# A change to a kernel

A Trainium2 kernel in Tile. Each change is traced through the code before it is run; then its result is given, and at the end why.

## The inputs

From the reference program:

~~~python
D_MODEL = 1024
BATCH = 1
SEQ = 1024
DEPTH = 2
DEC_BATCH = 8
DEC_SEQ = 4
PAST_LEN = 8192
PAGE_SIZE = 128
N_A_LAYERS = DEPTH // 2
N_B_LAYERS = DEPTH - N_A_LAYERS
GROUP_SIZE = 16
N_GROUPS = D_MODEL // GROUP_SIZE
STATE_N = 64
HEAD_DIM = 64
N_HEADS = D_MODEL // HEAD_DIM
N_KV_HEADS = 4
Q_PER_KV = N_HEADS // N_KV_HEADS
WINDOW = 128
D_FF = 4 * D_MODEL
EPS = 1e-6
DT_MIN = 1e-3
DT_MAX = 1e-1
F32 = jnp.float32
kernel_name = "yoco_s5_swa_sink_decoder_step"
_drawn_inputs = setup_inputs
def setup_inputs(seed: int = 0) -> dict:
    key = jax.random.key(seed)
    ks = jax.random.split(key, 32)
    def nrm(k, shape, scale):
        return jax.random.normal(k, shape, F32) * scale
    n_idx = jnp.arange(STATE_N, dtype=F32)
    a_shape = (N_A_LAYERS, N_GROUPS, STATE_N)
    return {
        "x_prompt": nrm(ks[0], (BATCH, SEQ, D_MODEL), 1.0),
        "x_sample": nrm(ks[1], (DEC_BATCH, DEC_SEQ, D_MODEL), 1.0),
        "state_ssm_re": nrm(ks[2], (N_A_LAYERS, DEC_BATCH, N_GROUPS, STATE_N), 0.5),
        "state_ssm_im": nrm(ks[3], (N_A_LAYERS, DEC_BATCH, N_GROUPS, STATE_N), 0.5),
        "cache_k": nrm(ks[4], (DEC_BATCH, WINDOW, N_KV_HEADS, HEAD_DIM), 1.0),
        "cache_v": nrm(ks[5], (DEC_BATCH, WINDOW, N_KV_HEADS, HEAD_DIM), 1.0),
        "norm_mix": 1.0 + nrm(ks[6], (DEPTH, D_MODEL), 0.02),
        "norm_ffn": 1.0 + nrm(ks[7], (DEPTH, D_MODEL), 0.02),
        "ssm_a_re": -0.5 + nrm(ks[8], a_shape, 0.01),
        "ssm_a_im": math.pi * n_idx + nrm(ks[9], a_shape, 0.01),
        "ssm_log_dt": jax.random.uniform(ks[10], (N_A_LAYERS, N_GROUPS), F32,
                                         minval=math.log(DT_MIN), maxval=math.log(DT_MAX)),
        "ssm_b_re": nrm(ks[11], (N_A_LAYERS, N_GROUPS, STATE_N, GROUP_SIZE), (2 * GROUP_SIZE) ** -0.5),
        "ssm_b_im": nrm(ks[12], (N_A_LAYERS, N_GROUPS, STATE_N, GROUP_SIZE), (2 * GROUP_SIZE) ** -0.5),
        "ssm_c_re": nrm(ks[13], (N_A_LAYERS, N_GROUPS, GROUP_SIZE, STATE_N), (2 * STATE_N) ** -0.5),
        "ssm_c_im": nrm(ks[14], (N_A_LAYERS, N_GROUPS, GROUP_SIZE, STATE_N), (2 * STATE_N) ** -0.5),
        "ssm_d": nrm(ks[15], (N_A_LAYERS, D_MODEL), 0.5),
        "ssm_w_glu": nrm(ks[16], (N_A_LAYERS, D_MODEL, 2 * D_MODEL), D_MODEL ** -0.5),
        "kv_norm": 1.0 + nrm(ks[17], (D_MODEL,), 0.02),
        "w_kv": nrm(ks[18], (D_MODEL, 2 * N_KV_HEADS * HEAD_DIM), D_MODEL ** -0.5),
        "k_norm": 1.0 + nrm(ks[19], (HEAD_DIM,), 0.02),
        "w_q": nrm(ks[20], (N_B_LAYERS, D_MODEL, N_HEADS * HEAD_DIM), D_MODEL ** -0.5),
        "q_norm": 1.0 + nrm(ks[21], (N_B_LAYERS, HEAD_DIM), 0.02),
        "attn_sinks": nrm(ks[22], (N_B_LAYERS, N_HEADS), 0.5),
        "w_o": nrm(ks[23], (N_B_LAYERS, N_HEADS * HEAD_DIM, D_MODEL), (N_HEADS * HEAD_DIM) ** -0.5),
        "w_up": nrm(ks[24], (DEPTH, D_MODEL, D_FF), D_MODEL ** -0.5),
        "w_down": nrm(ks[25], (DEPTH, D_FF, D_MODEL), D_FF ** -0.5),
    }
def setup_inputs(seed=0):
    import zlib
    import numpy as np
    out = dict(_drawn_inputs(seed))
    spreads = {}
    factors = {'ssm_a_re': 14.255, 'kv_norm': 2.865, 'k_norm': 2.827, 'q_norm': 8.0, 'attn_sinks': 8.0}
    for name, (base, spread) in spreads.items():
        noise = np.random.default_rng([zlib.crc32(name.encode()), seed]).standard_normal(out[name].shape)
        drawn = base * np.exp(spread * noise) if base else spread * noise
        out[name] = __import__('jax').numpy.asarray(drawn.astype(out[name].dtype))
    for name, factor in factors.items():
        out[name] = (out[name] * factor).astype(out[name].dtype)
    return out
~~~

## The kernel

This version passes the check below. Parts that the changes do not touch are left out, as marked.

~~~python
import math
from contextlib import ExitStack
import numpy as np
from concourse import mybir
import concourse.bass as bass
F=mybir.dt.float32; R=mybir.dt.float32r; I32=mybir.dt.int32
AF=mybir.ActivationFunctionType; OP=mybir.AluOpType
P=128; D=1024; NT=1056; NB=352; NH=528; KT=8; DFF=4096; EPS=1e-6
G=64; LC=8; NCH=128
SLOT=2176
TOK=[128*j for j in range(8)]+[NT-P]
NEG=-1e30
# ... lines 13 to 39 left out
    return dict(cst=c,nd=nd,ns=ns,sel=sel)
class Core:
    def __init__(self, ctx, tc, I, consts):
# ... lines 43 to 59 left out
        self.ex=g.tile([P,1216],F,name="ex"); self.ex2=g.tile([P,256],F,name="ex2")
# ... lines 61 to 70 left out
        self.rtok=self.sm(9)
        self.wi=0; self.wfree=None
    def psum(self, **tags):
        self.pools.close()
        self.pp={t:self.pools.enter_context(self.tc.tile_pool(name="ps_"+t,bufs=n,space=bass.MemoryType.PSUM,reuse_waits="tile")) for t,n in tags.items()}
# ... lines 76 to 79 left out
    def slot(self, i, dt=F, shape=(P,SLOT)):
        return self.g.tile(list(shape),dt,name=f"S{i}",tag=f"S{i}")
    def wt(self, i, dt=F, shape=(P,1024)):
        return self.g.tile(list(shape),dt,name=f"W{i}",tag=f"W{i}")
# ... lines 84 to 87 left out
        self.rbc=self.rt[:,0:NT]; self.tqa=self.rt[:,NT:2464]
# ... lines 89 to 91 left out
    def load(self, i, ap, kt, m):
        t=self.wt(i,F,(P,kt,m))
        self.nc.sync.dma_start(t,ap)
        return t
    def split(self, i, raw, gam=None, eng=None):
        nc=self.nc; kt,m=raw.shape[1],raw.shape[2]
        hi=self.wt(3+i,R,(P,kt,m)); lo=self.wt(6+i,R,(P,kt,m))
# ... lines 99 to 107 left out
    def prep(self, jobs):
        raws={}; ws={}; wid={}; lru=[0,1,2]
        at={}
        for i,j in enumerate(jobs):
            if j.get('w') is None: continue
            c=j.get('wid',lru[0]); lru.remove(c); lru.append(c); wid[i]=c
            at.setdefault(i-j.get('la',3),[]).append((0,i))
            at.setdefault(i-j.get('sa',2),[]).append((1,i))
        def loads(k):
            for o,i in at.get(k,[]):
                if o==0: raws[i]=self.load(wid[i],*jobs[i]['w'])
        def splits(k):
            for o,i in at.get(k,[]):
                if o==1: ws[i]=self.split(wid[i],raws.pop(i),jobs[i].get('gam'),jobs[i].get('eng'))
        return jobs,ws,loads,splits
    def run(self, st):
        jobs,ws,loads,splits=st
        prev=None
        for i,j in enumerate(jobs):
            loads(i)
            if 'pre' in j: j['pre']()
            if prev is not None: prev()
            if 'mid' in j: j['mid']()
            splits(i)
            prev=j['mm'](ws.pop(i,None))
        if prev is not None: prev()
    def acc_tile(self):
        return [self.bank("acc") for _ in range(3)]
    late=()
    def mm_tile(self, ps, hi, lo, c0, X, start=True, stop=True, mid=None, kts=None, K=None):
        nc=self.nc; K=K or len(X)
        for k in (kts if kts is not None else range(K)):
            if self.late and k: self.late.pop(0)()
            if len(self.late)>4: self.late.pop(0)()
            if mid is not None: mid(k)
            x=X[k]
            for part,w in ((0,hi),(1,hi),(0,lo)):
                wk=w[:,k,c0:c0+P]
                for nb in range(3):
                    nc.tensor.matmul(ps[nb][:,:NB],wk,x[:,part,nb*NB:(nb+1)*NB],
                        start=start and k==0 and part==0 and w is hi, stop=stop and k==K-1 and w is lo)
    def mm_last(self, ps, hi, lo, c0, X):
        for nb in range(3):
            for k,x in enumerate(X):
                if self.late and k: self.late.pop(0)()
                for part,w in ((0,hi),(1,hi),(0,lo)):
                    self.nc.tensor.matmul(ps[nb][:,:NB],w[:,k,c0:c0+P],x[:,part,nb*NB:(nb+1)*NB],start=k==0 and part==0 and w is hi,stop=k==len(X)-1 and w is lo)
    def nb(self,ap,i): return ap[:,i*NB:(i+1)*NB]
# ... lines 156 to 161 left out
    def xpart(self, x, t, gam, p, eng=None):
        nc=self.nc
        if gam is None:
            if p==0: nc.scalar.copy(t[:,0,:],x)
            else: (eng or nc.vector).tensor_tensor(t[:,1,:],x,t[:,0,:].bitcast(F),op=OP.subtract)
        else:
            if p==0: nc.scalar.mul(t[:,0,:],x,gam)
            else: nc.vector.scalar_tensor_tensor(t[:,1,:],x,gam,t[:,0,:].bitcast(F),op0=OP.mult,op1=OP.subtract)
    def xsq(self, x, first, tmp=None):
        nc=self.nc; tmp=self.sqx if tmp is None else tmp
        if first: nc.scalar.square(self.acc,x)
        else:
            nc.scalar.square(tmp,x)
            nc.vector.tensor_tensor(self.acc,self.acc,tmp,op=OP.add)
    def rms_tok(self):
        nc=self.nc
        ps=self.bank()
        for j in range(9):
            nc.tensor.matmul(ps[:,j:j+1],self.acc[:,TOK[j]:TOK[j]+P],self.ones,start=True,stop=True)
        r=self.rtok
        nc.vector.tensor_scalar(r,ps[:,:9],1.0/D,EPS,op0=OP.mult,op1=OP.add)
        nc.gpsimd.tensor_tensor(r,r,self.mhalf[:,:9],op=OP.pow)
        return r
    def bcast_tok(self, r, dst):
        nc=self.nc
        for j0,n in ((0,4),(4,4),(8,1)):
            ps=self.bank()
            for j in range(j0,j0+n):
                nc.tensor.transpose(ps[:,(j-j0)*P:(j-j0+1)*P],r[:,j:j+1].to_broadcast([P,P]),self.ident)
            if n>1: nc.scalar.copy(dst[:,j0*P:(j0+n)*P],ps)
            else: nc.scalar.copy(dst[:,1024:1056],ps[:,96:128])
    def mlp(self, w_up, w_down, X, H, final, first_mid=None):
        nc=self.nc; jobs=[]; kr=3 if first_mid else 1
        hs={}; first=[]
        free=list(H)
        def up(i):
            def mm(w):
                ps=self.acc_tile()
                def mid(k):
                    if i==0 and first_mid: first_mid(k)
                    if i==1 and k==kr: self.rms_tok()
                    if i==1 and k==kr+3: self.bcast_tok(self.rtok,self.rbc)
                self.mm_tile(ps,w[0],w[1],0,X,mid=mid)
                def evac():
                    c=free.pop(0); s=self.hl(c); hs[i]=(c,s)
                    for nb in range(3):
                        sl=slice(nb*NB,(nb+1)*NB)
                        t=self.tmp(); q=self.tmp()
                        nc.vector.scalar_tensor_tensor(t,ps[nb][:,:NB],0.0,self.rbc[:,sl],op0=OP.max,op1=OP.mult)
                        nc.scalar.square(s[:,0,sl],t)
                        nc.gpsimd.tensor_tensor(q,t,t,op=OP.mult)
                        nc.vector.tensor_tensor(s[:,1,sl],q,s[:,0,sl].bitcast(F),op=OP.subtract)
                if i==0:
                    first.append(evac); return None
                if i==1: first.pop()()
                return evac
            return dict(w=(w_up[:,i*P:(i+1)*P].rearrange("(k p) m -> p k m",p=P),8,P),mm=mm)
        def down(e,mp):
            def mm(w):
                Hs=[hs[4*e+k][1] for k in range(4)]
                pss=[self.acc_tile(),self.acc_tile()]
                def ev(j):
                    m=2*mp+j
                    for nb in range(3):
                        xn=self.nb(self.x[m],nb)
                        nc.vector.tensor_tensor(xn,xn,pss[j][nb][:,:NB],op=OP.add)
                    if e==7: final(m)
                if e==7 and mp==0:
                    for j in range(2): self.mm_tile(pss[j],w[0],w[1],j*P,Hs,kts=range(3))
                    for j in range(2): self.mm_tile(pss[j],w[0],w[1],j*P,Hs,kts=range(3,4))
                    ev(0)
                else:
                    self.mm_tile(pss[0],w[0],w[1],0,Hs)
                    ev(0)
                    (self.mm_last if e==7 and mp==3 else self.mm_tile)(pss[1],w[0],w[1],P,Hs)
                if mp==3:
                    for k in range(4): free.append(hs.pop(4*e+k)[0])
                return lambda: ev(1)
            return dict(w=(w_down[e*512:(e+1)*512,mp*256:(mp+1)*256].rearrange("(k p) m -> p k m",p=P),4,256),mm=mm)
        for e in range(8):
            for i in range(4*e+(1 if e else 0),min(4*e+5,32)): jobs.append(up(i))
            for mp in range(4): jobs.append(down(e,mp))
        return jobs
    def s_ops(self, gam, xd):
        nc=self.nc; V=nc.vector; A=nc.scalar; mult,add,sub=OP.mult,OP.add,OP.subtract
        op=[{} for _ in range(4)]; Z=lambda:None
        lo=lambda m: self.x[m][:,0:NH]; up=lambda m: self.x[m][:,NH:NT]
        d=self.ex[:,0:NH]; g1=self.ex[:,NH:2*NH]
# ... lines 250 to 302 stand in the diff
        EV=(7,9,0,2); OD=(1,3,5,4)
        def load(p):
# ... lines 305 to 315 stand in the diff
            if n=='1': src=a11
            if n=='2': src=a12
            if n=='4': src=a22
            if n=='5': src=Z.s[0]
            if n=='6': src=Z.s[1]; V.tensor_tensor(src,a11,Z.s[0],op=OP.subtract)
            if n=='7': src=Z.s[2]; V.tensor_tensor(src,a21,a11,op=OP.subtract)
            if n=='3': src=Z.s[3]; V.tensor_tensor(src,a12,Z.s[1],op=OP.add)
            A.copy(w[:,0],src)
            V.tensor_tensor(w[:,1],src,w[:,0].bitcast(F),op=OP.subtract)
            sets[p,n]=w
        def prod(p,n,js,bank,start,stop,mid=None):
            w=sets[p,n]
            for j in js:
                if mid: mid(j)
                o=op[j][n]
                for part,q in ((0,0),(1,0),(0,1)):
                    for h in range(2):
                        T.matmul(bank[:,h,0:264],w[:,q,j,:],o[:,part,264*h:264*h+264],start=start and j==js[0] and part==0 and q==0,stop=stop and j==js[-1] and q==1,skip_group_check=True)
        v2=lambda ap: ap.rearrange("p (h n) -> p h n",h=2)
        ns=[0,0]
        def tot(a,bank):
            s=self.tqa[:,NH*(ns[0]%2):NH*(ns[0]%2)+NH]; ns[0]+=1
            V.tensor_tensor(v2(s),v2(a),bank[:,:,0:264],op=OP.add); return s
        def emit(s,p,i,h):
            V.scalar_tensor_tensor(s,s,0.0,self.rbc[:,NH*h:NH*h+NH],op0=OP.max,op1=OP.mult)
# ... lines 341 to 346 stand in the diff
            def slot(n):
                def mm(_):
                    if n=='1':
                        b['A']=self.pp["A"].tile([P,2,512],F,name="b_A",tag="b_A")
                        prod(p,'1',range(4),b['A'],True,True)
                        return lambda: A.copy(v2(c1),b['A'][:,:,0:264])
                    if n=='2':
                        prod(p,'2',range(4),q('2'),True,True)
                        return lambda: emit(tot(c1,b['2']),p,0,0)
                    if n=='2a': prod(p,'2',range(3),q('2'),True,True)
                    if n=='2b':
# ... lines 358 to 403 stand in the diff
            return [dict(mm=slot(n),mid=mid(i)) for i,n in enumerate(ORD)]
        hs={}
        def hload(e):
            hs[e]=[self.hl(i) for i in (OD if e%2 else EV)]
            for k in range(4): nc.sync.dma_start(hs[e][k][:,1,:].bitcast(F),hd[4*e+k])
        def xload(m):
            self.x[m]=self.g.tile([P,NT],F,name=f"x{m}",tag=f"x{m}"); nc.sync.dma_start(self.x[m],xd[m])
        def hsplit(e,k):
            t=hs[e][k]; r=t[:,1,:].bitcast(F)
            A.copy(t[:,0,:],r); V.tensor_tensor(t[:,1,:],r,t[:,0,:].bitcast(F),op=OP.subtract)
# ... lines 414 to 419 stand in the diff
                        xn=self.nb(self.x[m],nb)
                        V.tensor_tensor(xn,xn,pss[j][nb][:,:NB],op=OP.add)
                    if e==7: final(m)
                self.mm_tile(pss[0],w[0],w[1],0,hs[e])
                ev(0)
                (self.mm_last if e==7 and mp==3 else self.mm_tile)(pss[1],w[0],w[1],P,hs[e])
# ... lines 426 to 441 stand in the diff
        S=self.Ss=[self.slot(i) for i in range(13)]; W=[self.wt(i) for i in range(9)]; X=self.x; ident=self.ident
        mult,add,sub=OP.mult,OP.add,OP.subtract
        x_t=[s[:,0:2048].rearrange("p (r d) -> p r d",r=2) for s in S[9:13]]
        def pc(t,a,n): return t[:,a:a+n]
        v3=lambda ap,g: ap.rearrange("p (g n) -> p g n",g=g)
        E_=[pc(S[i],0,1024).rearrange("p (c g k) -> p c g k",c=2,g=4) for i in (0,1)]
        U_=[v3(pc(S[i],1024,1152),8) for i in (0,1)]
        PT_=[v3(pc(S[i],0,1024),8) for i in (2,3)]
# ... lines 450 to 454 left out
        zs=v3(pc(S[7],1024,512),4)
# ... lines 456 to 467 left out
        ex=self.ex
        ap9=pc(ex,0,576).rearrange("p (c g t) -> p c g t",c=2,g=32)
        Shi=pc(ex,576,512).rearrange("p (c b g) -> p c b g",c=2,b=8)
        Hf=pc(ex,1088,64).rearrange("p (c g) -> p c g",c=2)
        rho8=pc(ex,1152,32); rp=pc(ex,1184,8); Dg=pc(ex,1192,8); ssq=pc(ex,1200,9)
# ... lines 473 to 527 left out
        are=pc(pr,0,32); aim=pc(pr,32,32); ldt=pc(pr,64,32); dt=pc(pr,96,32)
# ... lines 529 to 533 left out
        pg=self.bank()
        T.matmul(pg,self.selg,g2,start=True,stop=True)
        MAG=12582912.0
        def vexp(dst,src,n,t):
            k=t[:,0:n]; r=t[:,n:2*n]; q=t[:,2*n:3*n]; kf=t[:,3*n:4*n]; ki=kf.bitcast(I32)
            cf=[1/5040.,1/720.,1/120.,1/24.,1/6.,0.5,1.0]
            stt=V.scalar_tensor_tensor; ts=V.tensor_scalar
            return [lambda: ts(r,src,88.0,-87.0,op0=OP.min,op1=OP.max),
                lambda: ts(k,r,1.4426950408889634,MAG,op0=mult,op1=add),
                lambda: ts(k,k,MAG,None,op0=sub),
                lambda: stt(r,k,-0.693359375,r,op0=mult,op1=add),
                lambda: stt(r,k,2.12194440e-4,r,op0=mult,op1=add),
                lambda: ts(k,k,127.0,None,op0=add),
                lambda: ts(q,r,cf[0],None,op0=mult),
                lambda: V.tensor_copy(ki,k)]+[lambda c=c: stt(q,q,c,r,op0=add,op1=mult) for c in cf[1:2]]+[
                lambda: ts(ki,ki,23,None,op0=OP.logical_shift_left)]+[lambda c=c: stt(q,q,c,r,op0=add,op1=mult) for c in cf[2:]]+[
                lambda: stt(dst,q,1.0,kf,op0=add,op1=mult)]
# ... lines 551 to 556 left out
        ts,stt=V.tensor_scalar,V.scalar_tensor_tensor
        w1,w2,w3,w4,nr=[pc(pr,576+32*i,32) for i in range(5)]
        A1=[lambda: ts(th[:,1,:],th[:,0,:],8.0,None,op0=mult),
# ... lines 560 to 563 left out
            lambda: ts(kk,kk,MAG,None,op0=sub)]
        A1+=[lambda c=c,src=src: stt(rr,kk,-c,src,op0=mult,op1=add) for c,src in ((c1,thf),(c2,rr),(c3,rr))]
        A1+=[lambda: ts(rr,rr,3.1415925,-3.1415925,op0=OP.min,op1=OP.max),
            lambda: stt(ra,rr,-1.0,rr,op0=mult,op1=OP.max),
# ... lines 568 to 577 left out
        A.activation(pc(W[6],256,256),ra,AF.Sin,scale=-1.0,bias=self.halfpi)
# ... lines 579 to 599 left out
        for c,src in ((0,cn),(1,sn)):
            PL.tensor_copy(B16[:,c,:,1],src[:,1,:]); PL.tensor_copy(A8[:,c,:,1],src[:,5,:])
        pt=[pt0,pt1]
        for lo,j in ((2,2),(4,3),(8,4)): grow(PL,B16,lo,lo,sd(j),pt)
# ... lines 604 to 606 left out
        V.tensor_tensor(w3,ab[1],aim,op=mult)
        V.tensor_tensor(w2,nr,are,op=mult)
        V.tensor_tensor(w4,ab[1],are,op=mult)
        V.tensor_tensor(nr,nr,aim,op=mult)
        V.tensor_tensor(w2,w2,w3,op=add)
        V.tensor_tensor(w4,w4,nr,op=sub)
# ... lines 613 to 620 left out
        for lo,n,s in ((2,1,1),(3,2,2),(5,4,4)):
# ... lines 622 to 678 left out
        def s1_e(ft,eng=PL,t=None):
            gs=gsl(ft); t=[a[:,0:448].rearrange("p (g t e) -> p g t e",g=4,t=7) for a in t or pt]
            E=E_[ft%2]
# ... lines 682 to 684 left out
        def s1_q(ft):
# ... lines 686 to 692 left out
            t0,t1=[sp[ft-1][:,c,:].rearrange("p (g t e) -> p g t e",g=4,t=8) for c in range(2)]
# ... lines 694 to 750 left out
        def s2_rot(ft,part):
            E=E_[ft%2]; Er,Ei=E[:,0],E[:,1]; tt=V.tensor_tensor
            t0,t1=[t[:,0:512].rearrange("p (g k) -> p g k",g=4) for t in (dt0,dt1)]
            s=sp[ft]; Sr,Si=[s[:,c].rearrange("p (g k) -> p g k",g=4) for c in range(2)]
            if part:
# ... lines 756 to 762 left out
                tt(Hr,Hr,Sr,op=sub); tt(Hi,Hi,Si,op=add)
                return
            tt(t0,Si,Ei,op=mult); tt(t1,Sr,Ei,op=mult)
            tt(Sr,Sr,Er,op=mult); tt(Si,Si,Er,op=mult)
            tt(Sr,Sr,t0,op=add); tt(Si,Si,t1,op=sub)
# ... lines 768 to 770 left out
        def s3_y(ft,mid):
            A.copy(Hf[:,:,gsl(ft)],H_[:,:,:,136])
            Tt=T_[ft%2]; U=U_[ft%2]; Q=Q_[ft%2]
            for b in range(2):
                if b: mid()
# ... lines 776 to 785 left out
        def s3_zt(ft):
# ... lines 787 to 794 left out
            A.copy(zs[0:8].rearrange("p t (g c) -> p g t c",g=8),pb[0:8,:].rearrange("p (g t c) -> p g t c",g=8,t=4))
        def s3_zT(ft):
# ... lines 797 to 802 left out
            for t in range(4):
                T.transpose(pb[:,(3-t)*8:(3-t)*8+8],zs[0:8,t,:],ident[0:8,0:8])
            A.copy(X[ft][:,1024:1056],pb[:,0:32])
        ok=lambda i: 0<=i<8
        zl=self.zs=[]
        def split_z(n,eng=None):
            for k in range(len(zl),n): zl.append(self.xsplit(X[k],self.ZO[k],eng=eng))
        self.psum(aux=3,s=2,c=1)
        s1_e(0); s1_p0(); s1_u(0); xs_row(0); s1_U(0); s1_PT(0); s1_q(0); s1_p(1); xs_row(1)
        for i in range(-1,7):
# ... lines 813 to 815 left out
            K=lambda: s1_K(i+1) if ok(i+1) else None
            if ok(i): s3_y(i,K)
            else: K()
# ... lines 819 to 827 left out
        self.psum(aux=5,acc=3); self.new_rt()
# ... lines 829 to 858 left out
    def glu(self, w, final, tail, rest, states, last):
        nc=self.nc; I=self.I
        def first(wt):
            ps=self.g0=self.acc_tile(); done=[0]
            def go(n):
                self.mm_tile(ps,wt()[0],wt()[1],0,self.zs,kts=range(done[0],n),K=8); done[0]=n
            return go
        self.glu_first=first
        xs=self.ex[0:32,0:1024]
# ... lines 868 to 874 left out
                for i in range(4):
                    r=4*h+i
                    nc.tensor.transpose(pb[:,i*P:i*P+P],x_t[r//2][:,r%2,c],self.ident)
                nc.scalar.copy(self.x[m][:,0:1024].rearrange("p (k t) -> p t k",t=8)[:,4*h:4*h+4,:],pb.rearrange("p (t k) -> p t k",t=4))
                return
            pb=self.bank()
            nc.tensor.transpose(pb[:,0:32],xs[:,c],self.ident[:32,:32])
            nc.scalar.copy(self.x[m][:,1024:1056],pb[:,0:32])
# ... lines 883 to 896 stand in the diff
                    else:
                        for nb in range(3):
                            t=self.tmp(); xn=self.nb(self.x[m],nb)
                            nc.vector.tensor_tensor(t,ps[nb][:,:NB],self.nb(self.rbc,nb),op=OP.mult)
                            nc.vector.tensor_tensor(xn,xn,t,op=OP.add)
                        final(m)
                return evac
            c0=(D if gate else 0)+m*P
            d=dict(w=(w[:,c0:c0+P].rearrange("(k p) m -> p k m",p=P),8,P),mm=mm)
# ... lines 906 to 912 stand in the diff
        nc=self.nc; I=self.I; V=nc.vector; A=nc.scalar; T=nc.tensor; PL=nc.gpsimd
        gkv=self.gcol[:,24:32]; gq=self.gcol[:,32:40]
        self.kf=[self.acc,self.sqx]
        self.q=[None]*8; self.vw=self.ex2
        t18=self.sm(18); s18=self.sm(18)
        rb=self.rtok.unsqueeze(2).to_broadcast([P,9,2])
        pend=[]
        def norm(dst,g,sq):
# ... lines 921 to 933 left out
            def bc(i):
# ... lines 935 to 938 left out
                if n>1: d=dst()[:,j0*P:(j0+n)*P]; s=pb
                else: d=dst()[:,1024:1056]; s=pb[:,96:128]
                V.scalar_tensor_tensor(d,d,g,s,op0=OP.mult,op1=OP.mult)
            return [lambda: A.square(sq(),dst()),ms,spread]+[lambda i=i: bc(i) for i in range(3)]
        nrm=[]
        sc={}
        def norm_row(dst,g):
            if not sc:
                t=self.slot(qs[3],R)
                sc['hi']=t[:,0:NT]; sc['lo']=t[:,NT:2*NT]; sc['b']=self.g.tile([P,592],R,name="exb",tag="exb")[:,0:P]
                A.copy(sc['b'].rearrange("p (h n) -> p h n",h=2),self.bones.unsqueeze(2).to_broadcast([P,2,64]))
            e=self.ex
            rs=[e[:,64:416],e[:,768:1120]]; us=[e[:,416:768],self.tq[3],self.tq[2]]
            def lo(i):
                V.tensor_tensor(self.nb(sc['lo'],i),self.tq[i],self.nb(sc['hi'],i).bitcast(F),op=OP.subtract)
            def sq():
                for i in range(3):
                    d=self.nb(dst(),i)
                    A.square(self.nb(sc['hi'],i),d); PL.tensor_tensor(self.tq[i],d,d,op=OP.mult)
                for i in range(3): lo(i)
            pbs=[None]*3
            def a(i):
                pb=pbs[i]=self.bank()[:,:NB]; r=rs[i%2]; u=us[i]
                T.matmul(pb,sc['b'],self.nb(sc['hi'],i),start=True,stop=False)
                T.matmul(pb,sc['b'],self.nb(sc['lo'],i),start=False,stop=True)
# ... lines 964 to 971 left out
            def c(i):
                d=self.nb(dst(),i); V.scalar_tensor_tensor(d,d,g,us[i],op0=OP.mult,op1=OP.mult)
# ... lines 974 to 980 left out
        def tile(dst,g,w,gam,kt=None,old=False,last=False):
            def mm(wt):
                ps=self.acc_tile()
                def mid(k):
                    if kt==1:
                        if k==1: self.rms_tok()
                        if k==4: self.bcast_tok(self.rtok,self.rbc)
                    if k>3 and nrm: nrm.pop(0)()
                    if last and self.early and k: self.early.pop(0)()
                self.mm_tile(ps,wt[0],wt[1],0,X,mid=mid)
                def evac_n():
                    rest=nrm[:] if kt is None else []
                    if rest: nrm.clear()
                    for nb in range(3): V.tensor_tensor(self.nb(dst(),nb),ps[nb][:,:NB],self.nb(self.rbc,nb),op=OP.mult)
                    for f in rest: f()
                    nrm.extend(norm_row(dst,g))
                    if kt!=1: nrm.pop(0)()
                def evac():
                    while nrm: nrm.pop(0)()
                    for nb in range(3): A.copy(self.nb(dst(),nb),ps[nb][:,:NB])
                    pend.extend(norm(dst,g,(lambda: self.sq7) if last else (lambda: self.tqa[:,0:NT])))
                if kt==0: A.preload_act_table_set('natural_log_exp_and_others'); k0.append(evac_n); return None
                if kt==1: k0.pop()()
                return evac if old else evac_n
            return dict(w=(w.rearrange("(k p) m -> p k m",p=P),8,P),mm=mm,gam=gam)
        vps=[]
        def vjob(h):
            def mm(wt):
                vps.append(wt)
                if h==0: return None
                ob=[]
                self.v=self.slot(vs)[:,0:2048].rearrange("p (b d) -> p b d",b=8)
                def ev(j):
                    o=ob[j//2][:,(j%2)*256:(j%2)*256+256]
                    A.mul(self.v[:,j,:] if j<8 else self.vw,o,self.rtok[:,j:j+1])
                for j in range(9):
                    if j%2==0: ob.append(self.bank("acc"))
                    o=ob[-1][:,(j%2)*256:(j%2)*256+256]
                    for k in range(8):
                        x=X[k]; hi,lo=vps[k//4]
                        xh=x[:,0,TOK[j]:TOK[j]+P]; xl=x[:,1,TOK[j]:TOK[j]+P]
                        T.matmul(o,xh,hi[:,k%4,:],start=k==0,stop=False)
                        T.matmul(o,xh,lo[:,k%4,:],start=False,stop=False)
                        T.matmul(o,xl,hi[:,k%4,:],start=False,stop=k==7)
# ... lines 1025 to 1032 left out
            return dict(w=(I['w_kv'][512*h:512*h+512,256:512].rearrange("(k p) m -> p k m",p=P),4,256),mm=mm,gam=gkv[:,4*h:4*h+4])
        def q(m):
            if self.q[m] is None:
                t=self.slot(qs[m//2])
                self.q[m]=t[:,0:NT]; self.q[m+1]=t[:,NT:2*NT]
            return self.q[m]
        jobs=[tile(lambda t=t: self.kf[t],self.gqk[:,1:2],I['w_kv'][:,128*t:128*t+128],gkv,kt=t) for t in range(2)]
        jobs+=[vjob(0),vjob(1)]
        nv=len(jobs)+1
        jobs+=[tile(lambda m=m: q(m),self.gqk[:,0:1],I['w_q'][0][:,128*m:128*m+128],gq,old=m>5,last=m==7) for m in range(8)]
        jobs[nv]['sa']=1
        return jobs
    def attn(self, X, out, final):
        nc=self.nc; I=self.I; V=nc.vector; A=nc.scalar; T=nc.tensor; PL=nc.gpsimd
        mult,add,sub=OP.mult,OP.add,OP.subtract
        ident=self.ident; dma=nc.sync.dma_start
        Z=lambda:None
        CH=((0,2),(2,4),(4,6),(6,8))
        def setup():
            f32=lambda ap: ap.bitcast(F)
            Z.ex=self.g.tile([P,592],F,name="exb",tag="exb"); Z.nd=Z.ex[:,0:256]
# ... lines 1054 to 1074 left out
        st=[[self.sm(4) for _ in range(4)] for _ in range(2)]
# ... lines 1076 to 1088 left out
        live={}
# ... lines 1090 to 1129 left out
        def split_o(s):
            v,b=divmod(s,8)
            if Z.oh is None: Z.oh=self.g.tile([P,2,2,2,288],R,name="oh",tag="rt")
# ... lines 1133 to 1139 left out
        def oproj(v,c,m):
            n=256 if c<3 else 288
            pb=self.bank("acc"); o=Z.oh[:,c%2,:,:,:n]
            hi,lo=wts[v,m//4]; c0=(m%4)*P
# ... lines 1144 to 1192 left out
        def s_trans(v):
            S=Z.Ss; pb=self.bank("acc")
# ... lines 1195 to 1199 left out
        def s_pv(v):
            pb=self.bank("acc")
# ... lines 1202 to 1208 left out
        def outk():
            pb=self.bank("acc"); o=Z.ok
# ... lines 1211 to 1217 left out
        def early(i):
# ... lines 1219 to 1221 left out
            if i==4: scores(0,"acc"); soft(0)
            if i in (3,5): self.pend.pop(0)()
        self.early=[lambda i=i: early(i) for i in range(7)]
        def start():
# ... lines 1226 to 1228 left out
            self.scb=self.slot(X[2])[:,0:1152].rearrange("p (j n) -> p j n",j=9)
# ... lines 1230 to 1233 left out
        def w_load(v):
            for h in range(2):
                raws[h]=self.load(h,I['w_o'][0][256*v:256*v+256,512*h:512*h+512].rearrange("(k p) m -> p k m",p=P),2,512)
        def outs(n,last=False):
            for i in range(min(n,len(todo))):
                v,c,m=todo.pop(0)
                pend.append((c,m,oproj(v,c,m),m%4==1 and not last))
# ... lines 1241 to 1289 left out
        def ajob(i):
            def mm(w):
                if i==0:
                    self.psum(sc=2,pt=2,pv=1,acc=3); self.auxtag="acc"
# ... lines 1294 to 1296 left out
            return dict(mm=mm)
        def tail(w):
# ... lines 1299 to 1304 left out
            self.auxtag="aux"; self.new_rt()
            return None
        return [ajob(i) for i in range(8)]+[dict(mm=tail)]
    def y_out(self, slots, y_p, y_s):
        nc=self.nc; self.late=[]; n=[0]; bufs=[]
        yp=y_p[0].rearrange("(b p) d -> p b d",p=P); ys=y_s.rearrange("b q d -> q b d")
        def part(m,i):
            c=slice(m*P,m*P+P)
            def go():
                if not bufs: bufs.extend(self.slot(k) for k in slots)
# ... lines 1315 to 1322 left out
                    nc.scalar.copy(o[0:32,0:P],pb[0:32,0:P])
                    for q in range(4): nc.sync.dma_start(ys[3-q][:,c],o[8*q:8*q+8,0:P])
            return go
        def final(m):
            self.late.extend(part(m,i) for i in range(3))
        return final
def yoco_kernel(tc, I, C, out):
    with ExitStack() as ctx:
        c=Core(ctx,tc,I,C)
# ... lines 1332 to 1338 stand in the diff
            X1[m]=c.xsplit(c.x[m],XS[m]); c.xsq(c.x[m],m==0)
        up,f=c.mlp_s(I['w_up'][0],I['w_down'][0],so,xd,x1); jobs+=up; last.update(f)
        jobs+=c.kvq(X1,H[:4],H[4],out)
        XS2=H[:4]+[XS[i] for i in (0,1,2,5)]; H2=[H[4]]+[XS[i] for i in (3,4,6,7)]
        X2=[None]*8
        def x2(m,a,b,p):
            if X2[m] is None: X2[m]=c.hl(XS2[m])
            c.xpart(c.x[m][:,a:b],X2[m][:,:,a:b],g[:,40+m:41+m],p)
        jobs+=c.attn(XS,out,x2)
        def sq(m): c.xsq(c.x[m],m==0,c.rbc if m%2 else c.sqx)
        up=c.mlp(I['w_up'][1],I['w_down'][1],X2,H2,c.y_out(XS2[:4],out['y_p'],out['y_s']),sq)
        up[0].update(wid=2,la=2,sa=1,pre=lambda: c.psum(aux=2,acc=6),eng=c.nc.gpsimd); up[1].update(wid=0,sa=1); up[2].update(wid=1)
        st.append(c.prep(jobs+up))
        def early():
            _,ws,loads,splits=st[0]
# ... lines 1354 to 1358 left out
        st.append(c.ssm([out['re_p'],out['im_p']],[out['re_s'],out['im_s']],early))
        c.run(st[0])
        while c.late: c.late.pop(0)()
_INS=['x_prompt','x_sample','state_ssm_re','state_ssm_im','cache_k','cache_v','norm_mix','norm_ffn','ssm_a_re','ssm_a_im','ssm_log_dt',
      'ssm_b_re','ssm_b_im','ssm_c_re','ssm_c_im','ssm_d','ssm_w_glu','kv_norm','w_kv','k_norm','w_q','q_norm','attn_sinks','w_o','w_up','w_down']
_OUTS=[('y_p',(1,1024,1024)),('y_s',(8,4,1024)),('re_p',(1,1,64,64)),('im_p',(1,1,64,64)),('k_p',(1,128,4,64)),('v_p',(1,128,4,64)),
       ('re_s',(1,8,64,64)),('im_s',(1,8,64,64)),('k_s',(8,128,4,64)),('v_s',(8,128,4,64))]
def kernel(**inputs):
# ... lines 1367 to 1370 left out
    arrays,I,C,out={},{},{},{}
    for name in _INS:
        a=np.ascontiguousarray(inputs[name])
        arrays[f"in_{name}_dram"]=a
        I[name]=nc.dram_tensor(f"in_{name}_dram",a.shape,mybir.dt.from_np(a.dtype),kind="ExternalInput").ap()
# ... lines 1376 to 1384 left out
~~~

## The check

Each version is built for the chip and then run in the instruction-level simulator with its race detector on. The run must end, and the outputs must be finite and agree with the reference within bounds. A version can fail by a data race, a semaphore race, a deadlock, NaN or inf, wrong values, a read of memory that it has not written, or a refusal by the build. The simulator fills memory that was never written with NaN and refuses most reads of bytes that still belong to an earlier tile. Tile gives a tile its slot at its first write; tiles of one tag take their slots in the order in which the code first writes them, while other ready work may be reordered; a deadlock over slots is found when the kernel is built.

## Change 1, to the kernel above

~~~diff
--- before.py
+++ after.py
@@ -250,53 +250,52 @@
         def two(i):
             t=self.slot(i,R); return [t[:,1088*u:1088*u+NT].rearrange("p (a n) -> p a n",a=2) for u in range(2)]
         def xt(m): return self.g.tile([P,2,NH],R,name=f"xo{m}",tag=f"x{m}")
-        def put(j,n,dst,src,g=None):
+        def hi(j,n,dst,src,g=None):
             op[j][n]=dst
-            if g is None:
-                A.copy(dst[:,0],src); V.tensor_tensor(dst[:,1],src,dst[:,0].bitcast(F),op=sub)
-            else:
-                A.mul(dst[:,0],src,g); V.scalar_tensor_tensor(dst[:,1],src,g,dst[:,0].bitcast(F),op0=mult,op1=sub)
+            if g is None: A.copy(dst[:,0],src)
+            else: A.mul(dst[:,0],src,g)
+            def low():
+                if g is None: V.tensor_tensor(dst[:,1],src,dst[:,0].bitcast(F),op=sub)
+                else: V.scalar_tensor_tensor(dst[:,1],src,g,dst[:,0].bitcast(F),op0=mult,op1=sub)
+            return low
         ga=lambda j: gam[:,2*j:2*j+1]; gb=lambda j: gam[:,2*j+1:2*j+2]
-        def t1(j,dst):
-            V.tensor_tensor(d,up(2*j),lo(2*j),op=sub); put(j,'5',dst,d,ga(j))
-        def t2(j,dst):
-            A.mul(g1,up(2*j+1),gb(j))
-            V.scalar_tensor_tensor(Z.e,d,ga(j),g1,op0=mult,op1=sub); put(j,'6',dst,Z.e)
-        def t3(j,dst):
-            V.scalar_tensor_tensor(g1,up(2*j),ga(j),g1,op0=mult,op1=sub); put(j,'7',dst,g1)
-        def t4(j,dst=None):
-            V.scalar_tensor_tensor(Z.e,lo(2*j+1),gb(j),Z.e,op0=mult,op1=add)
-            if dst is not None: put(j,'4',dst,Z.e)
-        b11=lambda j,dst: put(j,'1',dst,lo(2*j),ga(j))
-        b21=lambda j,dst: put(j,'2',dst,lo(2*j+1),gb(j))
-        b22=lambda j,dst: put(j,'3',dst,up(2*j+1),gb(j))
+        stt=V.scalar_tensor_tensor
+        def diff(j): V.tensor_tensor(d,up(2*j),lo(2*j),op=sub)
+        def gx(j): A.mul(g1,up(2*j+1),gb(j))
+        def s2(j): stt(Z.e,d,ga(j),g1,op0=mult,op1=sub)
+        def s4(j): stt(d,lo(2*j+1),gb(j),Z.e,op0=mult,op1=add)
+        def s3(j): stt(Z.e,up(2*j),ga(j),g1,op0=mult,op1=sub)
+        def own(j):
+            l=[hi(j,'3',xt(2*j+1),g1),hi(j,'4',xt(2*j),d)]
+            for f in l: f()
+        def full(j,t12,b,t3):
+            diff(j); l5=hi(j,'5',t12[1],d,ga(j)); gx(j); l1=hi(j,'1',b[0],lo(2*j),ga(j))
+            s2(j); l5(); l6=hi(j,'6',t12[0],Z.e); l2=hi(j,'2',b[1],lo(2*j+1),gb(j))
+            l1(); s4(j); l6(); l2(); s3(j); l7=hi(j,'7',t3,Z.e); own(j); l7()
         def ready(m):
             self.xsq(self.x[m],m==0)
             nc.sync.dma_start(xd[m],self.x[m])
             if m==1:
                 Z.e=self.g.tile([P,592],F,name="exb",tag="exb")[:,0:NH]
-                a=two(7); t1(0,a[1]); t2(0,a[0]); a=two(11); t3(0,a[0]); t4(0,a[1])
-                a=two(10); b11(0,a[0]); b21(0,a[1]); Z.h=two(12); b22(0,Z.h[0])
-            if m==3:
-                a=two(9); t1(1,a[1]); t2(1,a[0]); t3(1,Z.h[1]); t4(1)
-                b11(1,xt(0)); b21(1,xt(1))
+                Z.h=two(12); full(0,two(10),two(7),Z.h[0])
+            if m==3: full(1,two(11),two(9),Z.h[1])
         def free(k):
+            if k==0:
+                t=two(8); diff(2); l5=hi(2,'5',t[1],d,ga(2)); gx(2); s2(2); l5(); l6=hi(2,'6',t[0],Z.e); s4(2); l6(); s3(2)
             if k==1:
-                a=two(8); put(1,'4',a[0],Z.e); b22(1,a[1])
-            if k==2: a=two(0); t1(2,a[1]); t2(2,a[0])
-            if k==3: b11(2,xt(2)); b21(2,xt(3))
-            if k==4: a=two(1); t3(2,a[0]); t4(2,a[1])
-            if k==5: Z.h=two(3); b22(2,Z.h[0])
-            if k==6: Z.b=two(2); t1(3,Z.b[1]); b11(3,xt(4))
+                t=two(0); l=[hi(2,'1',t[0],lo(4),ga(2)),hi(2,'2',t[1],lo(5),gb(2))]
+                for f in l: f()
+                own(2)
+            if k==2: Z.b=two(2); hi(3,'1',Z.b[0],lo(6),ga(3))()
+            if k==3: Z.h=two(1); hi(2,'7',Z.h[0],Z.e)()
+            if k==4: Z.t=two(3); diff(3); hi(3,'5',Z.t[1],d,ga(3))()
         def late(n):
-            if n==0: b21(3,xt(5)); t2(3,Z.b[0])
-            if n==1: t3(3,Z.h[1])
-            if n==2: Z.c=two(5); t4(3,Z.c[0])
-            if n==3: b22(3,Z.c[1])
-        return op,ready,free,late
+            if n==0: l2=hi(3,'2',Z.b[1],lo(7),gb(3)); gx(3); s2(3); l6=hi(3,'6',Z.t[0],Z.e); l2(); s4(3); l6()
+            if n==1: s3(3); own(3); hi(3,'7',Z.h[1],Z.e)()
+        return op,ready,free,late,Z
     def mlp_s(self, w_up, w_down, sops, xd, final):
         nc=self.nc; V=nc.vector; A=nc.scalar; T=nc.tensor; jobs=[]; Z=lambda:None
-        op,ready,free,late=sops
+        op,ready,free,late=sops[:4]
         hd=self.dp.tile([32,P,NT],F,name="hd")
         wv=w_up.rearrange("(j a k) m -> a k j m",a=2,k=P)
         raw={}; sets={}; S={}
@@ -305,11 +304,11 @@
             ts=[self.wt(0,F,(P,4,256)),self.wt(2,F,(P,4,256))] if p%2==0 else [self.wt(1,F,(P,4,256)),Z.E[0].rearrange("p (j m) -> p j m",j=4)]
             for a in range(2): nc.sync.dma_start(ts[a],wv[a][:,:,256*p:256*p+256])
             raw[p]=ts
-        TAG=(3,6,5,8,4,7)
+        TAG=(3,6,None,5,8,4,7)
         ORD0='1256473'; ORD='1265743'
         def prep(p,n):
             r1,r2=raw[p]; i=(ORD if p else ORD0).index(n)
-            w=self.wt(TAG[i],R,(P,2,4,P)) if i<6 else Z.w6
+            w=self.wt(TAG[i],R,(P,2,4,P)) if i!=2 else Z.w6
             a11,a21,a12,a22=r1[:,:,0:P],r1[:,:,P:256],r2[:,:,0:P],r2[:,:,P:256]
             if n in '56' and (p,1) not in S:
                 S[p,1]=Z.s[0]; V.tensor_tensor(Z.s[0],a21,a22,op=OP.add)
@@ -341,6 +340,14 @@
             q=Z.st[ns[1]%4]; ns[1]+=1
             A.square(q,s); nc.sync.dma_start(hd[2*p+i][:,NH*h:NH*h+NH],q)
         c1,u2,u3=self.sqx[:,0:NH],self.sqx[:,NH:NT],self.ex[:,0:NH]
+        def room(k):
+            if k==5: t=self.slot(5); Z.E=[t[:,0:1024],t[:,1088:2112]]
+            if k==6: Z.w6=self.slot(4,R)[:,0:1024].rearrange("p (a j m) -> p a j m",a=2,j=4)
+            if k==7:
+                t=self.slot(6); Z.E+=[t[:,0:1024]]
+                Z.st=[t[:,1088+NH*i:1088+NH*i+NH] for i in range(2)]+[self.ex[:,NH:2*NH],sops[4].e]
+            if k in (5,7): Z.s=[e[:,512*i:512*i+512].rearrange("p (j m) -> p j m",j=4) for e in Z.E[1:3] for i in range(2)]
+            if k==6: prep(0,'5')
         def pair(p):
             b={}
             def q(n): b[n]=self.pp["q"].tile([P,2,512],F,name="b_q",tag="b_q"); return b[n]
@@ -358,46 +365,39 @@
                         prod(p,'2',(3,),b['2'],False,True)
                         def f(): b['s']=tot(c1,b['2'])
                         return f
-                    if n=='5': prod(p,'5',range(4),q('5'),True,True,(lambda j: self.rms_tok() if j==2 else None) if p==0 else None)
+                    if n=='5': prod(p,'5',range(4),q('5'),True,True,(lambda j: self.rms_tok() if j==0 else None) if p==0 else None)
+                    if n=='4a': prod(p,'4',(0,1),q('4'),True,True)
+                    if n=='4b':
+                        prod(p,'4',(2,3),b['4'],False,True)
+                        def f():
+                            emit(b['s'],p,0,0); emit(b['s2'],p,1,1); emit(tot(u3,b['4']),p,1,0)
+                        return f
                     if n=='4':
                         prod(p,'4',range(4),q('4'),True,True)
-                        if p: return lambda: emit(tot(u3,b['4']),p,1,0)
+                        return lambda: emit(tot(u3,b['4']),p,1,0)
                     if n=='6':
-                        prod(p,'6',range(4),b['A'],False,True,(lambda j: self.bcast_tok(self.rtok,self.rbc) if j==2 else None) if p==0 else None)
-                        def f():
-                            A.copy(v2(u2),b['A'][:,:,0:264])
-                            if p==0: emit(b['s'],p,0,0)
-                        return f
+                        prod(p,'6',range(4),b['A'],False,True)
+                        return lambda: A.copy(v2(u2),b['A'][:,:,0:264])
                     if n=='7':
-                        prod(p,'7',range(4),b['A'],False,True)
+                        prod(p,'7',range(4),b['A'],False,True,(lambda j: self.bcast_tok(self.rtok,self.rbc) if j==2 else None) if p==0 else None)
                         def f():
                             A.copy(v2(u3),b['A'][:,:,0:264])
-                            s=tot(u3,b['5'])
-                            emit(s,p,1,1)
-                            if p==0: emit(tot(u3,b['4']),p,1,0)
+                            b['s2']=tot(u3,b['5'])
+                            if p: emit(b['s2'],p,1,1)
                         return f
                     if n=='3':
                         prod(p,'3',range(4),b['5'],False,True)
                         return lambda: emit(tot(u2,b['5']),p,0,1)
                 return mm
             if p==0:
-                def m0():
-                    self.psum(aux=2,A=1,q=2)
-                    t=self.slot(4); Z.E=[t[:,0:1024],t[:,1088:2112]]
-                    t=self.slot(6); Z.E+=[t[:,0:1024]]; Z.st=[t[:,1088+NH*i:1088+NH*i+NH] for i in range(2)]
-                    Z.s=[e[:,512*i:512*i+512].rearrange("p (j m) -> p j m",j=4) for e in Z.E[1:3] for i in range(2)]
-                    prep(0,'5'); late(0); load(1)
-                def m4():
-                    Z.w6=self.g.tile([P,2,4,P],R,name="w6",tag="x6")
-                    t=self.g.tile([P,2,NH],F,name="hst",tag="x7"); Z.st+=[t[:,0],t[:,1]]
-                    prep(0,'3')
-                mids=[m0,lambda: (prep(0,'6'),late(1)),lambda: (late(2),prep(0,'4')),lambda: (prep(0,'7'),late(3)),m4,None,
-                    lambda: prep(1,'1'),lambda: prep(1,'2')]
-                return [dict(mm=slot(n),**({'mid':f} if f else {})) for n,f in zip(('1','2a','5','2b','6','4','7','3'),mids)]
+                mids=[lambda: (self.psum(aux=2,q=2,A=1),room(7),late(0),load(1)),lambda: prep(0,'6'),None,lambda: prep(0,'4'),lambda: late(1),
+                    lambda: prep(0,'7'),lambda: prep(0,'3'),lambda: prep(1,'1'),lambda: prep(1,'2')]
+                return [dict(mm=slot(n),**({'mid':f} if f else {})) for n,f in zip(('1','2a','5','2b','6','4a','7','4b','3'),mids)]
             def mid(i):
                 def f():
                     if i==1 and p<15: load(p+1)
-                    if i==4 and p==15: hload(0); xload(0); xload(1)
+                    if i==2 and p==15: hload(0)
+                    if i>4 and p==15: hsplit(0,2*i-10); hsplit(0,2*i-9)
                     if i<5: prep(p,ORD[i+2])
                     elif p<15: prep(p+1,ORD[i-5])
                 return f
@@ -414,6 +414,7 @@
         def down(e,mp):
             def mm(w):
                 pss=[self.acc_tile(),self.acc_tile()]
+                if e==0 and mp==0: pss.reverse()
                 def ev(j):
                     m=2*mp+j
                     for nb in range(3):
@@ -426,16 +427,17 @@
                 return lambda: ev(1)
             def mid():
                 if e==0 and mp==0:
-                    hsplit(0,0); self.psum(aux=2,acc=6)
-                    for k in range(1,4): hsplit(0,k)
-                if e==0 and mp<3: xload(2*mp+2); xload(2*mp+3)
-                if mp==0 and e<7: hload(e+1)
+                    self.psum(aux=2,acc=6)
+                    for m in range(8): xload(m)
+                if mp==(e==0) and e<7: hload(e+1)
                 if mp>1 and e<7: hsplit(e+1,2*mp-4); hsplit(e+1,2*mp-3)
-            return dict(w=(w_down[e*512:(e+1)*512,mp*256:(mp+1)*256].rearrange("(k p) m -> p k m",p=P),4,256),mm=mm,mid=mid)
+            d=dict(w=(w_down[e*512:(e+1)*512,mp*256:(mp+1)*256].rearrange("(k p) m -> p k m",p=P),4,256),mm=mm,mid=mid)
+            if e==0 and mp<3: d['la'],d['sa']=((7,3),(7,1),(3,1))[mp]
+            return d
         for p in range(16): jobs+=pair(p)
         for e in range(8):
             for mp in range(4): jobs.append(down(e,mp))
-        return jobs,dict(load=lambda: load(0),prep=lambda: (prep(0,'1'),prep(0,'2')))
+        return jobs,dict(load=lambda: load(0),prep=lambda: (prep(0,'1'),prep(0,'2')),free=lambda k: (free(k),room(k)))
     def ssm(self, out_p, out_s, early):
         nc=self.nc; I=self.I; V=nc.vector; A=nc.scalar; PL=nc.gpsimd; T=nc.tensor
         self.psum(aux=8)
@@ -883,14 +885,24 @@
         def job(i):
             m=i//2; gate=i%2==0
             def mm(wt):
-                ps=self.acc_tile() if i else self.g0
+                if i==15: pg=self.acc_tile()
+                ps=self.g0 if i==0 else self.acc_tile() if i!=14 else None
                 def mid(k):
                     if i==0 and k==4: rest()
                     if i==0 and k==6: states()
-                    if i==15: last['free'](k)
                     if i in(1,3):
                         for u in range(3*k//2,3*(k+1)//2): resid(4*(i//3)+u//3,u%3)
-                self.mm_tile(ps,wt[0],wt[1],0,self.zs,mid=mid,kts=None if i else range(3,8),K=8)
+                if i==14: last['w']=wt; return None
+                if i==15:
+                    wg=last['w']
+                    for k in range(9):
+                        if k<8: self.mm_tile(pg,wg[0],wg[1],0,self.zs,kts=(k,),K=8)
+                        if k==7:
+                            for nb in range(3): nc.scalar.activation(self.nb(self.rbc,nb),pg[nb][:,:NB],AF.Sigmoid)
+                        if k:
+                            self.mm_tile(ps,wt[0],wt[1],0,self.zs,kts=(k-1,),K=8)
+                            last['free'](k-1)
+                else: self.mm_tile(ps,wt[0],wt[1],0,self.zs,mid=mid,kts=None if i else range(3,8),K=8)
                 def evac():
                     if gate:
                         for nb in range(3): nc.scalar.activation(self.nb(self.rbc,nb),ps[nb][:,:NB],AF.Sigmoid)
@@ -906,7 +918,7 @@
             if i==0: d.update(pre=pre,wid=1,eng=nc.gpsimd)
             if i==1: d['mid']=lambda: self.psum(aux=2,acc=6)
             if i==13: d['pre']=lambda: last['load']()
-            if i==14: d['mid']=lambda: last['prep']()
+            if i==15: d['mid']=lambda: last['prep']()
             return d
         return [job(i) for i in range(16)]
     def kvq(self, X, qs, vs, out):
@@ -1332,7 +1344,7 @@
         g=c.gcol; st=[]
         XS=[7,9,10,11,12,8,0,2]; H=[1,3,5,4,6]
         xd=c.dp.tile([8,P,NT],F,name="xd")
-        so=c.s_ops(g[:,16:24],xd); last=dict(free=so[2])
+        so=c.s_ops(g[:,16:24],xd); last={}
         jobs=c.glu(I['ssm_w_glu'][0],so[1],None,lambda: st[1][0](),lambda: st[1][1](),last)
         X1=[None]*8
         def x1(m):
~~~

### Trace

1. Hunks, in order.
   - `s_ops`: `put`/`t1..t4` become `hi`/`low` with `full`, `own`, new `free(0..4)` and `late(0..1)`. Touches slots 0,1,2,3,7..12, tags x0..x7, `d`, `g1`, `Z.e`. Returns `Z` too.
   - `TAG` gets `None` at index 2, served by `Z.w6`.
   - New `room(5,6,7)`: slots 5, 4, 6; `Z.E`, `Z.s`, `Z.st`.
   - `pair`: product 4 split into 4a/4b, emits moved, `hload`/`hsplit` moved, PSUM pools reordered.
   - `down`: `pss.reverse()`, `xload` gathered, `la`/`sa` changed.
   - `glu`: jobs 14 and 15 merged into one loop of nine trips over two accumulators.
   - Kernel: `last={}`.

2. Operand arithmetic, `full(0)`. `s2` writes `Z.e` from `d` and `g1`. `l5()` reads `d` before `s4` overwrites it, and `l6()` reads `Z.e` before `s3` overwrites it. `own` then splits `g1` ('3') and `d` ('4'), and `l7` splits `Z.e`. The values equal the old ones. `xt(0)` and `xt(1)` come after the last reads of `x[0]` and `x[1]` (`l1`, `l2`, `s3`). Clean.

3. Partial steps for j=2 and 3. `free(0)` leaves '4' in `d` and '7' in `Z.e`. `free(1)` reads `d` through `own(2)`; `free(3)` reads `Z.e`; `diff(3)` overwrites `d` only in `free(4)`. Of these steps, `late(0)` is the first to read `x[7]`, after job 15's evacuation. The order holds. The slot order of `self.ZO` is left out.

4. Merged job 15. Weight ids run 13:0, 14:2, 15:1, so job 14's pair sits in W5/W8 and job 15's in W4/W7. `prep(0,'1')` and `prep(0,'2')` write W3 and W6, last used by job 13. PSUM has acc=6: `pg` takes three banks and `ps` three, job 13's having been evacuated in job 14's `prev()`. The sigmoid follows `pg` k=7. Nothing is wrong with banks or weights.

5. Trips of `for k in range(9)`. k=0: `pg` only. k=1: `pg` 1, `ps` 0, `last['free'](0)`. k=6: `last['free'](5)`, so `room(5)`: `Z.E=[S5a,S5b]`, and `Z.s` has two entries. k=7: `free(6)`: `Z.w6` and `prep(0,'5')`, which needs only `Z.s[0]`. k=8: `ps` 7, then `last['free'](7)`. Because `free=lambda k: (free(k),room(k))`, this runs `room(7)`.

6. Is `room(7)` run again? The first mid of pair 0 reads `lambda: (self.psum(aux=2,q=2,A=1),room(7),late(0),load(1))`. Yes, a second call.
   - First call: `t=self.slot(6)` makes tile T1; `Z.E=[S5a,S5b,T1a]`; `Z.st` is in T1.
   - Second call: `t=self.slot(6)` makes tile T2, same tag `S6`; `Z.E+=` appends T2a as a fourth entry; `Z.st` is rebuilt from T2.
   - `Z.s` comes from `Z.E[1:3]`, which is `[S5b,T1a]`. So `Z.s[2]` and `Z.s[3]` remain in T1, while `Z.st[0]` and `Z.st[1]` are in T2.

7. Could tag S6 have two slots? The `bufs` of pool `g` is left out. One copy of the 13 slots is 13×8704 = 113152 bytes per partition; two copies are 226304, above the roughly 208 KiB (212992) the Trainium skill's SBUF page gives as usable. So there is one slot.

8. First writes. T1 is first written at pair 0 index 5, `prep(0,'7')`: `V.tensor_tensor(src,a21,a11,...)` into `Z.s[2]`. T2 is first written in the 4b evacuation (index 8, `prev`): `emit(b['s'],p,0,0)` runs `A.square(q,s)` with `q=Z.st[0]`. T2 needs T1 released, and T1's release depends on all its accessors. These include `prep(1,'7')`, `prep(1,'3')` and so on up to `prep(15,'3')`, all later in the code.

9. Can those later accessors run while the square waits? `s` is a half of `tqa`, and `tot` alternates two halves. 4b's `tot(u3,b['4'])` reuses the half holding `b['s']`, so it waits for the square. That leaves `b['4']` unevacuated, one of the two `q` tiles. In pair 1, `q('2')` and `q('5')` need two `q` tiles, and only '5' of pair 0 can be freed. Its `tot` takes the other half, whose square (`emit(b['s2'])`) goes to `Z.st[1]`, also T2. Products therefore stop, weight tags such as W8 and W7 are not released, and the preps of later pairs cannot be issued. T1 is never released. The cycle closes: square → T1 release → later preps → matmuls → `q` tile → `tot` → square.

10. Remaining places. Products are ready in time: '2b' and '6' after `late(0)`, '4b' and '7' after `late(1)`. `rbc` is rewritten in product 7, before the first `emit`. Slots 7,9,0,2 hold operands '1' and '2', finished before `hload(0)` at i=2. In pair 15, down(0,0) is loaded into W0 at i=0, and its split at i=4 takes W3/W6, free after products 1 and 2. `hload(1)` at down(0,1) takes slots 1,3,5,4 after product 3. `pss.reverse()` changes only which tile is written first. `sops[4].e` exists from `ready(1)`. No second fault found.

11. Weighing. The only fault found is the double `room(7)`, which interleaves the lives of two tiles in one single-slot tag. It is met on every schedule and at slot allocation, before any simulation. The forecast is a deadlock over slot S6, found when the kernel is built.

Verdict before the run: it deadlocks (chance of passing: 4 in 100).

### Result

The version deadlocked.

~~~text
DeadlockException: Deadlock detected!
Tile S6_3802 (needed by I-4021, InstActivation from kernel.py::341) is waiting for a slot of tag 'S6' (without tag= or offset=, a tile's tag is its name) of pool 'g' (bufs=1); all of that tag's slots are held by S6_3781.
If the tiles on a line above must be live at the same time, raise bufs= for their tag or give some of them another tag.
  line 1393, in kernel: with _tile.TileContext(nc) as tc:
~~~

## Trying a fix

Step 6 found it: `room(7)` runs twice. S6_3781 is likely the first call's tile, still held for `Z.s[2]` and `Z.s[3]`; S6_3802, needed by I-4021 at `A.square(q,s)`, the second's. One call must go; trip 8's suffices.

~~~diff
--- before.py
+++ after.py
@@ -391,5 +391,5 @@
                 return mm
             if p==0:
-                mids=[lambda: (self.psum(aux=2,q=2,A=1),room(7),late(0),load(1)),lambda: prep(0,'6'),None,lambda: prep(0,'4'),lambda: late(1),
+                mids=[lambda: (self.psum(aux=2,q=2,A=1),late(0),load(1)),lambda: prep(0,'6'),None,lambda: prep(0,'4'),lambda: late(1),
                     lambda: prep(0,'7'),lambda: prep(0,'3'),lambda: prep(1,'1'),lambda: prep(1,'2')]
                 return [dict(mm=slot(n),**({'mid':f} if f else {})) for n,f in zip(('1','2a','5','2b','6','4a','7','4b','3'),mids)]
~~~

One S6 tile then holds both `Z.s[2:4]` and `Z.st[0:2]`, in columns 0 to 1023 and 1088 to 2143 of 2176, so the square needs no second slot. Trip 8 calls `room(7)` after the last product of both accumulators, so the order suits the slot. `Z.E` keeps three entries, which `Z.E[1:3]` and `Z.E[0]` need. The remaining risk is a fault hidden behind the deadlock, in pair 15's early `hload` or in the down weights; the printed order shows none. Chance of passing: 87 in 100.

The patched version passed the check.

The run confirms that the build now orders the program and that the outputs agree with the reference; the patched version was not run on a chip. It cures the fault, adds no order and gives up no part of the change. That one tile serves both uses is read from the code. Deleting the S6 set-up in trip 8 instead was not tried, and the merged job's hunks were tested only together.

## Why change 1 failed

Under Tile, as the stated check gives it, a slot is taken at a tile's first write; the release waits for the last accessor. Two tiles of a one-slot tag therefore cannot have interleaved lives. Before the change `m0` called `self.slot(6)` once, and the third entry of `Z.E`, with `Z.s[2]` and `Z.s[3]` in it, and the first two of `Z.st` all came from that one tile.

On a chip. The build stops while the instructions are being ordered, so no program exists and nothing reaches a chip.

The trace in hindsight. The forecast was right. Step 6 decided it, and step 8 named the waiting square.

One phrase in step 9 is false: "only '5' of pair 0 can be freed". Its last evacuation, `tot(u2,b['5'])`, takes the half of `tqa` that the unfinished square of `b['s2']` still reads, so neither `q` tile is freed. The step goes on to name that square as waiting too, and the cycle stands.

Step 7 inferred one slot because the pool's line is left out; the message settles it for S6. The byte totals 113152 and 226304 recount correctly. Step 3 left the slot order of `self.ZO` open; the patched version uses the same order, and it passes.

To carry over. When a change moves a set-up helper into a per-trip callback, count all its calls: a second call that makes a new tile of a one-slot tag while views kept from the first stay in use can deadlock the build.
